# A change to a kernel

A Trainium2 kernel in Tile. Each change is traced through the code before it is run; then its result is given, and at the end why.

## The inputs

From the reference program:

~~~python
D_MODEL = 1024
BATCH = 1
SEQ = 512
DEPTH = 2
N_MIXERS = 4
RMS_EPS = 1e-6
LN_EPS = 1e-5
NEG_INF = -1e30
BIG = 1e9
D_FF = -(-8 * D_MODEL // (3 * 256)) * 256
CONV_WIDTH = 31
NSA_HEAD_DIM = 64
NSA_HEADS = D_MODEL // NSA_HEAD_DIM
NSA_KV_GROUPS = 4
NSA_CMP_BLOCK = 32
NSA_CMP_STRIDE = 16
NSA_SLC_BLOCK = 64
NSA_TOP_N = 16
NSA_LOCAL_BLOCKS = 2
NSA_WINDOW = 512
NSA_Q_CHUNK = 32
NSA_PROJ = NSA_HEADS * NSA_HEAD_DIM + 6 * NSA_KV_GROUPS * NSA_HEAD_DIM + 3 * NSA_HEADS
ROPE_THETA = 500000.0
ROPE_DIMS = NSA_HEAD_DIM // 4
S5_GROUP = 16
S5_STATE = 64
S5_N_GROUPS = D_MODEL // S5_GROUP
POOL_WINDOWS = (2, 4, 8, 16)
POOL_GROUP = D_MODEL // len(POOL_WINDOWS)
kernel_name = 'hybrid_conv_nsa_s5_pool_trunk'
~~~

The reference program's inputs, by name, type and shape:

~~~text
x: float32 [1, 512, 1024]
positions: int32 [512]
norm_mix: float32 [2, 1024]
norm_ffn: float32 [2, 1024]
ffn_w_in: float32 [2, 1024, 5632]
ffn_w_out: float32 [2, 2816, 1024]
conv_w_in: float32 [1, 1024, 2048]
conv_b_in: float32 [1, 2048]
conv_w_dw: float32 [1, 31, 1024]
conv_b_dw: float32 [1, 1024]
conv_ln_g: float32 [1, 1024]
conv_ln_b: float32 [1, 1024]
conv_w_out: float32 [1, 1024, 1024]
nsa_w_in: float32 [1, 1024, 2608]
nsa_q_gain: float32 [1, 64]
nsa_k_gain: float32 [1, 3, 64]
nsa_cmp_pos: float32 [1, 2, 32, 64]
nsa_cmp_w1: float32 [1, 2, 2048, 64]
nsa_cmp_b1: float32 [1, 2, 64]
nsa_cmp_w2: float32 [1, 2, 64, 64]
nsa_w_out: float32 [1, 1024, 1024]
s5_lam_re: float32 [0, 64, 64]
s5_lam_im: float32 [0, 64, 64]
s5_log_step: float32 [0, 64]
s5_b_re: float32 [0, 64, 64, 16]
s5_b_im: float32 [0, 64, 64, 16]
s5_c_re: float32 [0, 64, 16, 64]
s5_c_im: float32 [0, 64, 16, 64]
s5_d: float32 [0, 1024]
s5_w_glu: float32 [0, 1024, 2048]
s5_b_glu: float32 [0, 2048]
pool_w: float32 [0, 4, 256, 256]
pool_scale: float32 [0, 1024]
~~~

## The kernel

This version passes the check below. Parts that the changes do not touch are left out, as marked.

~~~python
import math
from contextlib import ExitStack
import numpy as np
import concourse.bass as bass
import concourse.tile as tile
from concourse import mybir
from concourse._compat import with_exitstack
F32 = mybir.dt.float32
F32R = mybir.dt.float32r
BF16 = mybir.dt.bfloat16
I32 = mybir.dt.int32
AF = mybir.ActivationFunctionType
ALU = mybir.AluOpType
AX = mybir.AxisListType
PSUM = bass.MemoryType.PSUM
P = 128
T = 512
D = 1024
NK = 8
FF = 2816
NF = 22
DH = 64
TAPS = 31
NCMP = 31
NEG = -1e30
RMS_EPS = 1e-6
LN_EPS = 1e-5
SCALE = DH ** -0.5
NGRP = 4
REP = 4
VW = 448
V_NM0, V_NF0, V_NM1, V_NF1 = 0, 8, 16, 24
V_BA, V_BG, V_BDW, V_LNG, V_LNB = 32, 40, 48, 56, 64
V_QG, V_QGP, V_KG, V_KGP = 72, 73, 74, 77
V_CB = 80
V_INVF, V_SGN, V_ISR, V_NISR = 82, 83, 84, 85
V_BDW2 = 86
NVEC = V_BDW2 + 16
C_ID = 0
C_CADD = 128
C_CMUL = C_CADD + 256
NCST = C_CMUL + 128
N_MASK = 0
N_VM = 128
N_SEL = N_VM + 256
N_E = N_SEL + 72
NNSA = N_E + 768
DVE_CONV = (0, 1, 2, 3)
POOL_CONV = (4,)
PE_CONV = (5, 6, 7)
BAND_BUFS = 3
def _two_pi_pieces():
    rest, out = 2.0 * math.pi, []
    for _ in range(4):
        e = math.floor(math.log2(rest))
        q = 2.0 ** (e - 4)
        piece = math.floor(rest / q) * q
        out.append(piece)
        rest -= piece
    out.append(float(np.float32(rest)))
    return out
@with_exitstack
def trunk(ctx: ExitStack, tc: tile.TileContext, A, out):
    nc = tc.nc
    cst = ctx.enter_context(tc.tile_pool(name="cst", bufs=1))
    xp = ctx.enter_context(tc.tile_pool(name="xp", bufs=1))
    wp = ctx.enter_context(tc.tile_pool(name="wp", bufs=3))
    tp = ctx.enter_context(tc.tile_pool(name="tp", bufs=2))
    hx = [ExitStack()]
    hps = [hx[0].enter_context(tc.tile_pool(name="hp", bufs=1))]
    cnt = [0]
    def nm(s):
        cnt[0] += 1
        return f"{s}_{cnt[0]}"
    units = []
    def add(name, i, cols):
        units.append((A[name][i], cols))
    for i in range(8):
        add("cw_s", i, 512)
    for i in range(12):
        add("cw_in", i, 1024)
    for i in range(8):
        add("cw_out", i, 1024)
    def add_ffn(l):
        for i in range(4):
            add("fw_s", l * 4 + i, 1024)
        for i in range(40):
            add("fw_in", l * 40 + i, 1024)
        for m in range(8):
            for i in range(2):
                add("fw_o8", l * 16 + m * 2 + i, 1024)
            add("fw_o6", l * 8 + m, 768)
    add_ffn(0)
    for i in range(4):
        add("nw_s", i, 1024)
    for i in range(4):
        add("nw_k", i, 1024)
    for i in range(8):
        add("nw_q", i, 1024)
    for i in range(4):
        add("nw_v3", i, 840)
        if i % 2:
            add("nw_v2", i // 2, 560)
    for i in range(8):
        add("nw_o", i, 1024)
    add_ffn(1)
    raws, split = {}, {}
    state = {"next": 0}
    def w_dma(i):
        if i in raws or i >= len(units):
            return
        ap, cols = units[i]
        t = wp.tile([P, 1024], F32, tag="wr", name=f"wr{i}")
        nc.sync.dma_start(t[:, :cols], ap)
        raws[i] = t
    def w_split(i):
        if i in split or i >= len(units):
            return
        w_dma(i)
        cols = units[i][1]
        r = raws[i]
        hi = wp.tile([P, 1024], F32R, tag="wh", name=f"wh{i}", bufs=2)
        lo = wp.tile([P, 1024], F32R, tag="wl", name=f"wl{i}", bufs=2)
        nc.scalar.activation(hi[:, :cols], r[:, :cols], AF.Copy)
        nc.vector.tensor_tensor(lo[:, :cols], r[:, :cols], hi[:, :cols], ALU.subtract)
        split[i] = (hi, lo)
    def next_w(look=1):
        i = state["next"]
        state["next"] += 1
        for k in range(i, i + look + 1):
            w_split(k)
        for k in range(i, i + look + 3):
            w_dma(k)
        return split[i]
    vec = cst.tile([P, NVEC], F32, name="vec")
    nc.sync.dma_start(vec, A["vec"])
    x = [xp.tile([P, T], F32, tag=f"x{m}", name=f"x{m}") for m in range(NK)]
    for m in range(NK):
        nc.sync.dma_start(x[m], A["xT"][m])
        if m < 3:
            w_dma(m)
    wdw = cst.tile([P, NK * TAPS], F32, name="wdw")
    nc.gpsimd.dma_start(wdw, A["wdw"])
    cc = cst.tile([P, NCST], F32, name="cc")
    nc.gpsimd.dma_start(cc, A["cc"])
    ident = cc[:, C_ID:C_ID + 128]
    def v(col, n=1):
        return vec[:, col:col + n]
    ones1 = cst.tile([P, 1], F32, name="ones1")
    nc.gpsimd.memset(ones1, 1.0 / D)
    onesb = cst.tile([P, P], F32, name="onesb")
    nc.gpsimd.memset(onesb, 1.0 / D)
    halfpi = cst.tile([P, 1], F32, name="halfpi")
    nc.gpsimd.memset(halfpi, math.pi / 2)
    def mm3(ps, wh, wl, xh, xl, first, last):
        nc.tensor.matmul(ps, wh, xh, start=first, stop=False)
        nc.tensor.matmul(ps, wh, xl, start=False, stop=False)
        nc.tensor.matmul(ps, wl, xh, start=False, stop=last)
    def rsqrt(pool, a, rows, n, tag):
        y = pool.tile([rows, n], F32, tag=tag + "y", name=nm("rsy"), bufs=1)
        t = pool.tile([rows, n], F32, tag=tag + "t", name=nm("rst"), bufs=1)
        nc.vector.tensor_scalar(t.bitcast(I32), a.bitcast(I32), 1, None, ALU.logical_shift_right)
        nc.vector.tensor_scalar(y.bitcast(I32), t.bitcast(I32), -1.0, float(0x5F3759DF), ALU.mult, ALU.add)
        for _ in range(3):
            nc.vector.scalar_tensor_tensor(t, y, -0.5, y, ALU.mult, ALU.mult)
            nc.vector.tensor_tensor(t, t, a, ALU.mult)
            nc.vector.scalar_tensor_tensor(y, t, 1.5, y, ALU.add, ALU.mult)
        return y
    hh, hl = [None] * NK, [None] * NK
    def split_x(m, gcol):
        hh[m] = hps[0].tile([P, T], F32R, tag=f"hh{m}", name=nm(f"hh{m}"))
        hl[m] = hps[0].tile([P, T], F32R, tag=f"hl{m}", name=nm(f"hl{m}"))
        g = v(gcol + m)
        nc.scalar.activation(hh[m], x[m], AF.Copy, scale=g)
        nc.vector.scalar_tensor_tensor(hl[m], x[m], g, hh[m], ALU.mult, ALU.subtract)
    def sum_x(m, acc):
        if m == 0:
            nc.scalar.activation(acc, x[m], AF.Square)
        else:
            sq = tp.tile([P, T], F32, tag="sq", name=nm("sq"))
            nc.scalar.activation(sq, x[m], AF.Square)
            nc.gpsimd.tensor_tensor(acc, acc, sq, ALU.add)
    def finish_x(m, gcol, acc):
        split_x(m, gcol)
        sum_x(m, acc)
    def new_acc():
        return tp.tile([P, T], F32, tag="acc", name=nm("acc"), bufs=1)
    def norm_R(acc, pool, tag):
        ps = pool.tile([P, T], F32, tag=tag, name=nm("ssq"))
        for t in range(4):
            nc.tensor.matmul(ps[:, t:t + 1], acc[:, t * P:(t + 1) * P], ones1, start=True, stop=True)
        a = tp.tile([P, 4], F32, tag="ra", name=nm("ra"))
        nc.vector.tensor_scalar(a, ps[:, :4], RMS_EPS, None, ALU.add)
        r = rsqrt(tp, a, P, 4, "rs4")
        ps2 = pool.tile([P, T], F32, tag=tag, name=nm("rbc"))
        for t in range(4):
            nc.tensor.matmul(ps2[:, t * P:(t + 1) * P], r[:, t:t + 1].to_broadcast([P, P]), ident,
                             start=True, stop=True)
        R = tp.tile([P, T], F32, tag="Rb", name=nm("Rb"), bufs=1)
        nc.scalar.activation(R, ps2, AF.Copy)
        return r, R
    def proj_start(pool, tag):
        pss = [pool.tile([P, T], F32, tag=tag, name=nm("pp")) for _ in range(4)]
        for i in range(4):
            wh, wl = next_w()
            for k2 in range(2):
                k = 2 * i + k2
                for m in range(4):
                    c = slice(k2 * T + m * P, k2 * T + (m + 1) * P)
                    mm3(pss[m], wh[:, c], wl[:, c], hh[k], hl[k], k == 0, k == NK - 1)
        return pss
    def proj_tile(pool, tag):
        ps = pool.tile([P, T], F32, tag=tag, name=nm("pp"))
        wh, wl = next_w()
        for k in range(NK):
            c = slice(k * P, (k + 1) * P)
            mm3(ps, wh[:, c], wl[:, c], hh[k], hl[k], k == 0, k == NK - 1)
        return ps
    def conv_module():
        acc = new_acc()
        with ExitStack() as cx:
            cp = cx.enter_context(tc.tile_pool(name="cp", bufs=1, side="right"))
            ct = cx.enter_context(tc.tile_pool(name="ct", bufs=2, side="right"))
            px = ExitStack()
            pm = px.enter_context(tc.tile_pool(name="pm", bufs=4, space=PSUM))
            pc = px.enter_context(tc.tile_pool(name="pc", bufs=2, space=PSUM))
            pe = px.enter_context(tc.tile_pool(name="pe", bufs=1, space=PSUM))
            pa = px.enter_context(tc.tile_pool(name="pa", bufs=1, space=PSUM))
            pss = [pm.tile([P, T], F32, tag="pm", name=nm("pp")) for _ in range(4)]
            for k in range(NK):
                split_x(k, V_NM0)
                wh, wl = next_w()
                for m in range(4):
                    c = slice(m * P, (m + 1) * P)
                    mm3(pss[m], wh[:, c], wl[:, c], hh[k], hl[k], k == 0, k == NK - 1)
                if k >= 2:
                    sum_x(k - 2, acc)
            sum_x(6, acc)
            sum_x(7, acc)
            u = [cp.tile([P, 32 + T], F32, tag=f"u{i}", name=f"u{i}") for i in range(NK)]
            for i in range(NK):
                nc.gpsimd.memset(u[i][:, :32], 0.0)
            vch = [t[:, 32:] for t in u]
            vt = [None] * NK
            npe = len(PE_CONV)
            wtab = cp.tile([P, npe, 2, 32], F32, name="wtab")
            nc.gpsimd.dma_start(wtab, A["wtab"])
            i64 = cp.tile([P, 64], F32, name="i64")
            nc.gpsimd.dma_start(i64, A["i64"])
            wth = cp.tile([P, npe, 2, 32], F32R, name="wth")
            wtl = cp.tile([P, npe, 2, 32], F32R, name="wtl")
            nc.scalar.activation(wth, wtab, AF.Copy)
            nc.vector.tensor_tensor(wtl, wtab, wth, ALU.subtract)
            band = {}
            def make_band(j, g):
                b = []
                for s, w in ((0, wth), (1, wtl)):
                    t = cp.tile([P, 32, 64], F32R, tag=f"bd{s}", bufs=BAND_BUFS, name=f"bd{j}{g}{s}")
                    nc.gpsimd.tensor_tensor(
                        t, i64[:, None, :].to_broadcast([P, 32, 64]),
                        w[:, j, g, :].unsqueeze(2).to_broadcast([P, 32, 64]), ALU.mult)
                    b.append(t)
                band[j, g] = b
            _, R = norm_R(acc, pa, "pa")
            for n in range(BAND_BUFS):
                make_band(n // 2, n % 2)
            def glu(i, pA, pG):
                gr = ct.tile([P, T], F32, tag="A", bufs=3, name=f"gr{i}")
                nc.vector.tensor_tensor(gr, pG, R, ALU.mult)
                nc.scalar.activation(gr, gr, AF.Sigmoid, bias=v(V_BG + i))
                ar = ct.tile([P, T], F32, tag="B", bufs=3, name=f"ar{i}")
                nc.vector.tensor_tensor(ar, pA, R, ALU.mult)
                if i in PE_CONV:
                    dst = u[i][:, 32:].rearrange("p (two t) -> p t two", two=2)
                    ar, gr = (z.rearrange("p (t two) -> p t two", two=2) for z in (ar, gr))
                else:
                    dst = u[i][:, 32:]
                nc.vector.scalar_tensor_tensor(dst, ar, v(V_BA + i), gr, ALU.add, ALU.mult)
            def wtap(i, j):
                return wdw[:, i * TAPS + j:i * TAPS + j + 1]
            def conv_dve(chs, copy):
                cs = [pc.tile([P, T], F32, tag="pc", name=f"cv{i}") for i in chs]
                for c, i in zip(cs, chs):
                    nc.vector.tensor_scalar(c, u[i][:, 2:2 + T], wtap(i, 0), v(V_BDW + i), ALU.mult, ALU.add)
                for j in range(1, TAPS):
                    for c, i in zip(cs, chs):
                        nc.vector.scalar_tensor_tensor(c, u[i][:, 2 + j:2 + j + T], wtap(i, j), c,
                                                       ALU.mult, ALU.add)
                for c, i in zip(cs, chs):
                    vt[i] = c
                    if copy:
                        nc.scalar.activation(vch[i], c, AF.Copy)
                        vt[i] = vch[i]
            def conv_pool(i):
                c = cp.tile([P, T], F32, tag=f"cq{i}", name=f"cq{i}")
                nc.gpsimd.tensor_scalar(c, u[i][:, 2:2 + T], wtap(i, 0), v(V_BDW + i), ALU.mult, ALU.add)
                for j in range(1, TAPS):
                    t = ct.tile([P, T], F32, tag="ptap", bufs=3, name=nm("ptap"))
                    nc.scalar.activation(t, u[i][:, 2 + j:2 + j + T], AF.Copy, scale=wtap(i, j))
                    nc.gpsimd.tensor_tensor(c, c, t, ALU.add)
                vt[i] = c
            def conv_pe_load(j, i):
                ups = []
                for g in range(2):
                    f = cp.tile([P, 272], F32, tag=f"uf{g}", name=f"uf{i}{g}")
                    nc.gpsimd.memset(f[:, :16], 0.0)
                    for par in range(2):
                        nc.sync.dma_start(f[par * 64:par * 64 + 64, 16:],
                                          u[i][g * 64:g * 64 + 64, 32 + 256 * par:288 + 256 * par])
                    h_ = cp.tile([P, 272], F32R, tag=f"uh{g}", name=f"uh{i}{g}")
                    l_ = cp.tile([P, 272], F32R, tag=f"ul{g}", name=f"ul{i}{g}")
                    nc.scalar.activation(h_, f, AF.Copy)
                    nc.vector.tensor_tensor(l_, f, h_, ALU.subtract)
                    ups.append((h_, l_))
                return ups
            def conv_pe(j, i, ups):
                ps = pe.tile([P, 2, 256], F32, tag="pe", name=f"cpe{i}")
                for g in range(2):
                    bh, bl = band[j, g]
                    uh, ul = ups[g]
                    for s in range(16):
                        a = slice(16 - s, 272 - s)
                        m = slice(2 * s, 2 * s + 2)
                        mm3(ps[:, g, :], bh[:, m, :].rearrange("p a b -> p (a b)"),
                            bl[:, m, :].rearrange("p a b -> p (a b)"), uh[:, a], ul[:, a], s == 0, s == 15)
                    n = 2 * j + g + BAND_BUFS
                    if n < 2 * npe:
                        make_band(n // 2, n % 2)
                ce = ct.tile([P, 2, 256], F32, tag="B", bufs=3, name=f"ce{i}")
                for g in range(2):
                    nc.scalar.activation(ce[:, g, :], ps[:, g, :], AF.Identity, bias=v(V_BDW2 + 2 * i + g))
                c = cp.tile([P, 2, 256], F32, tag=f"c{j}", name=f"c{i}")
                for g in range(2):
                    for par in range(2):
                        nc.sync.dma_start(c[g * 64:g * 64 + 64, par, :], ce[par * 64:par * 64 + 64, g, :])
                vt[i] = c
            sh, st = {}, {}
            def ln_shift(chs):
                ps = pa.tile([P, T], F32, tag="pa", name="shift")
                for n, i in enumerate(chs):
                    nc.tensor.matmul(ps, onesb, vt[i], start=n == 0, stop=n == len(chs) - 1)
                s = ct.tile([P, T], F32, tag="s", name="s", bufs=1)
                nc.scalar.activation(s, ps, AF.Copy, scale=float(D / (128 * len(chs))))
                sh["s"] = s
            def ln_stat(i, first, last):
                if first:
                    st["m"] = pm.tile([P, T], F32, tag="pm", name="lnm")
                    st["q"] = pm.tile([P, T], F32, tag="pm", name="lnq")
                s = sh["s"]
                if i in PE_CONV:
                    nc.vector.tensor_tensor(vch[i].rearrange("p (t two) -> p two t", two=2), vt[i],
                                            s.rearrange("p (t two) -> p two t", two=2), ALU.subtract)
                else:
                    nc.vector.tensor_tensor(vch[i], vt[i], s, ALU.subtract)
                sq = ct.tile([P, T], F32, tag="A", bufs=3, name=f"lsq{i}")
                nc.scalar.activation(sq, vch[i], AF.Square)
                nc.tensor.matmul(st["m"], onesb, vch[i], start=first, stop=last)
                nc.tensor.matmul(st["q"], onesb, sq, start=first, stop=last)
            glu(0, pss[0], pss[1])
            glu(1, pss[2], pss[3])
            ups = {}
            for i in range(2, NK):
                pA = proj_tile(pm, "pm")
                pG = proj_tile(pm, "pm")
                glu(i, pA, pG)
                if i in PE_CONV:
# ... lines 367 to 370 left out
            conv_pe(npe - 1, PE_CONV[-1], ups[npe - 1])
            conv_dve(DVE_CONV[:2], True)
            for i in POOL_CONV:
                conv_pool(i)
            ln_shift(DVE_CONV[:2])
            order = DVE_CONV[:2] + POOL_CONV + PE_CONV
            for n, i in enumerate(order):
                ln_stat(i, n == 0, False)
            conv_dve(DVE_CONV[2:], False)
            for n, i in enumerate(DVE_CONV[2:]):
                ln_stat(i, False, n == len(DVE_CONV) - 3)
            mean = ct.tile([P, T], F32, tag="mean", name="mean", bufs=1)
            nc.scalar.activation(mean, st["m"], AF.Copy)
            m2 = ct.tile([P, T], F32, tag="B", name="m2", bufs=3)
            nc.scalar.activation(m2, st["m"], AF.Square)
            var = ct.tile([P, T], F32, tag="var", name="var", bufs=1)
# ... lines 387 to 390 left out
            po = cx.enter_context(tc.tile_pool(name="po", bufs=8, space=PSUM))
            for i in range(NK):
                nc.vector.tensor_tensor(vch[i], vch[i], mean, ALU.subtract)
                nc.vector.tensor_tensor(vch[i], vch[i], rs, ALU.mult)
                y = ct.tile([P, T], F32, tag="A", bufs=3, name=f"lny{i}")
                nc.scalar.activation(y, vch[i], AF.Silu, scale=v(V_LNG + i), bias=v(V_LNB + i))
                h_ = hps[0].tile([P, T], F32R, tag=f"hh{i}", name=f"ah{i}")
                l_ = hps[0].tile([P, T], F32R, tag=f"hl{i}", name=f"al{i}")
                nc.scalar.activation(h_, y, AF.Copy)
                nc.vector.tensor_tensor(l_, y, h_, ALU.subtract)
                if i == 0:
                    pss = [po.tile([P, T], F32, tag="po", name=nm("po")) for _ in range(NK)]
                wh, wl = next_w()
                for m in range(NK):
                    c = slice(m * P, (m + 1) * P)
                    mm3(pss[m], wh[:, c], wl[:, c], h_, l_, i == 0, i == NK - 1)
            acc = new_acc()
            for m in range(NK):
                nc.vector.tensor_tensor(x[m], x[m], pss[m], ALU.add)
                finish_x(m, V_NF0, acc)
        return acc
    def ffn(acc, gnext):
        with ExitStack() as cx:
            fp = cx.enter_context(tc.tile_pool(name="fp", bufs=1, side="right"))
            ft = cx.enter_context(tc.tile_pool(name="ft", bufs=2, side="right"))
            pm = cx.enter_context(tc.tile_pool(name="fpm", bufs=6, space=PSUM))
            pa = cx.enter_context(tc.tile_pool(name="fpa", bufs=2, space=PSUM))
            pss = proj_start(pm, "pm")
            _, R = norm_R(acc, pa, "pa")
            ah, al = [], []
            def act(f, pG, pU):
                g = ft.tile([P, T], F32, tag="g", name=nm("g"))
                nc.vector.tensor_tensor(g, pG, R, ALU.mult)
                nc.scalar.activation(g, g, AF.Silu)
                y = ft.tile([P, T], F32, tag="y", name=nm("y"))
                nc.vector.tensor_tensor(y, pU, R, ALU.mult)
                nc.vector.tensor_tensor(y, y, g, ALU.mult)
                h_ = fp.tile([P, T], F32R, tag=f"ah{f}", name=nm("ah"))
                l_ = fp.tile([P, T], F32R, tag=f"al{f}", name=nm("al"))
                nc.scalar.activation(h_, y, AF.Copy)
                nc.vector.tensor_tensor(l_, y, h_, ALU.subtract)
                ah.append(h_)
# ... lines 433 to 435 left out
            for f in range(2, NF):
                pG = proj_tile(pm, "pm")
                pU = proj_tile(pm, "pm")
                act(f, pG, pU)
            acc = new_acc() if gnext is not None else None
            for m in range(NK):
                ps = pm.tile([P, T], F32, tag="pm", name=nm("fo"))
# ... lines 443 to 448 left out
                nc.vector.tensor_tensor(x[m], x[m], ps, ALU.add)
                if gnext is not None:
                    finish_x(m, gnext, acc)
                else:
                    nc.sync.dma_start(out[m], x[m])
        return acc
    def rope_tables():
        cosT = cst.tile([P, T], F32, name="cosT")
        sinT = cst.tile([P, T], F32, name="sinT")
        pos = tp.tile([P, T], I32, tag="sq", name="pos")
        nc.gpsimd.dma_start(pos, A["positions"].partition_broadcast(P))
        pf = tp.tile([P, T], F32, tag="sq", name="posf")
        n = tp.tile([P, T], F32, tag="sq", name="ropen")
        g = nc.vector
        g.tensor_copy(pf, pos)
        g.tensor_scalar(pf, pf, v(V_INVF), None, ALU.mult)
        big = 1.5 * 2.0 ** 23
        g.tensor_scalar(n, pf, 1.0 / (2.0 * math.pi), big, ALU.mult, ALU.add)
        g.tensor_scalar(n, n, -big, None, ALU.add)
        for c in _two_pi_pieces():
            g.scalar_tensor_tensor(pf, n, -c, pf, ALU.mult, ALU.add)
# ... lines 470 to 472 left out
        nc.scalar.activation(n, pf, AF.Abs)
        nc.scalar.activation(cosT, n, AF.Sin, bias=halfpi, scale=-1.0)
        g.tensor_scalar(sinT, sinT, v(V_SGN), None, ALU.mult)
        g.tensor_scalar(cosT, cosT, v(V_ISR), v(V_NISR), ALU.mult, ALU.add)
        return cosT, sinT
    def nsa(acc, cosT, sinT, gnext):
        cx = ExitStack()
        def pool(cxx, name, bufs, **kw):
            return cxx.enter_context(tc.tile_pool(name=name, bufs=bufs, **kw))
        ap_ = pool(cx, "ap", 1, side="right")
        idb = ap_.tile([P, P], BF16, name="idb")
        nc.scalar.activation(idb, ident, AF.Copy)
        mskb = ap_.tile([P, P], BF16, name="mskb")
        kst, klo, kcb, vcb = {}, {}, [], {}
        rot_n = [0]
        def consts(p, n, nc_):
            z = p.tile([P, NNSA], F32, name=nm("cn"))
            nc.gpsimd.dma_start(z, A["cn"])
            selr = p.tile([P, 6, 12], F32R, name=nm("selr"))
            nc.scalar.activation(selr, z[:, N_SEL:N_SEL + 72].rearrange("p (a b) -> p a b", a=6), AF.Copy)
            er = p.tile([n, nc_, P], F32R, name=nm("er"))
            nc.scalar.activation(er, z[:n, N_E:N_E + nc_ * P].rearrange("p (a b) -> p a b", a=nc_), AF.Copy)
            rots = []
            for i in range(2):
                r_ = p.tile([P, T], F32, name=nm("rot"))
                nc.gpsimd.memset(r_, 0.0)
                rots.append(r_)
            return dict(z=z, selr=selr, er=er, rots=rots, p=p)
        def qk_sums(C, q, c, n, ps, first, last):
            sq = C["p"].tile([P, T], F32, tag="qsq", name=nm("qsq"))
            nc.scalar.activation(sq, q, AF.Square)
            sh_ = C["p"].tile([P, T], F32R, tag="qsh", name=nm("qsh"))
            sl_ = C["p"].tile([P, T], F32R, tag="qsl", name=nm("qsl"))
            nc.scalar.activation(sh_, sq, AF.Copy)
            nc.vector.tensor_tensor(sl_, sq, sh_, ALU.subtract)
            nc.tensor.matmul(ps[:n], C["selr"][:, c, :n], sh_, start=first, stop=False)
            nc.tensor.matmul(ps[:n], C["selr"][:, c, :n], sl_, start=False, stop=last)
        def qk_rs(C, ps, n):
            a = C["p"].tile([n, T], F32, tag="qa", name=nm("qa"))
            nc.vector.tensor_scalar(a, ps[:n], RMS_EPS, None, ALU.add)
            y = rsqrt(C["p"], a, n, T, "qr")
            yh = C["p"].tile([n, T], F32R, tag="qyh", name=nm("qyh"))
            yl = C["p"].tile([n, T], F32R, tag="qyl", name=nm("qyl"))
            nc.scalar.activation(yh, y, AF.Copy)
            nc.vector.tensor_tensor(yl, y, yh, ALU.subtract)
            return yh, yl
        def qk_gain(C, q, gc):
            nc.scalar.activation(q, q, AF.Copy, scale=v(gc))
            rot = C["rots"][rot_n[0] % len(C["rots"])]
            rot_n[0] += 1
            for b in (0, 64):
                nc.sync.dma_start(rot[b:b + 8], q[b + 8:b + 16])
                nc.sync.dma_start(rot[b + 8:b + 16], q[b:b + 8])
            t1 = C["p"].tile([P, T], F32, tag="t1", name=nm("t1"))
            nc.gpsimd.tensor_tensor(t1, rot, sinT, ALU.mult)
            nc.vector.tensor_tensor(q, q, cosT, ALU.mult)
            nc.vector.tensor_tensor(q, q, t1, ALU.add)
        def qk_norm(C, q, c, n, y, dst, pp, tag):
            bc = pp.tile([P, T], F32, tag=tag, name=nm("bc"))
            nc.tensor.matmul(bc, C["er"][:n, c, :], y[0], start=True, stop=False)
            nc.tensor.matmul(bc, C["er"][:n, c, :], y[1], start=False, stop=True)
            if dst is None:
                nc.vector.tensor_tensor(q, q, bc, ALU.mult)
            else:
                d, s = dst
                nc.vector.tensor_tensor(d, s(q), s(bc), ALU.mult)
# ... lines 539 to 543 left out
        kp = pool(sx, "kp", 1, side="right")
        w1 = {}
        for c in range(2):
            for hf in range(2):
                t = kp.tile([P, 16, P], F32, tag="w1", name=f"w1_{c}{hf}", bufs=2)
                nc.gpsimd.memset(t, 0.0)
                for par in range(2):
                    nc.gpsimd.dma_start(t[par * 64:par * 64 + 64, :, par * 64:par * 64 + 64],
                                        A["cw1"][c][:, 16 * hf:16 * hf + 16])
                w1[c, hf] = t
        kr = []
        for c in range(2):
            t = kp.tile([P, 2, 16, 34], F32, name=f"kr{c}")
            for a in range(2):
                nc.gpsimd.dma_start(t[:, a, :, 0], A["cpos"][:, c, :16])
                nc.gpsimd.dma_start(t[:, a, :, 33], A["cpos"][:, c, 16:])
            kr.append(t)
        C = consts(kp, 12, 6)
        nc.scalar.activation(mskb, C["z"][:, N_MASK:N_MASK + 128], AF.Copy)
        w2 = kp.tile([P, 2, P], F32, name="w2")
        nc.gpsimd.memset(w2, 0.0)
        for c in range(2):
            for par in range(2):
                nc.gpsimd.dma_start(w2[par * 64:par * 64 + 64, c, par * 64:par * 64 + 64], A["cw2"][c])
        pss = proj_start(px, "px")
        rt, R = norm_R(acc, p2, "p2")
        def to_cmp(c, a):
            return kr[c][:, a, :, 1:33].rearrange("p q n -> p n q")
        def seq16(t):
            return t.rearrange("p (n q) -> p n q", q=16)
        ks, oT = [], []
        box = {}
        def k_tile(c):
            br, a = divmod(c, 2)
            ps = pss[c] if c < 2 else proj_tile(px, "px")
            q = ap_.tile([P, T], F32, tag=f"kst{c}", name=nm("kraw"))
            nc.vector.tensor_tensor(q, ps, R, ALU.mult)
            ks.append(q)
            if c == 0:
                box["k"] = p2.tile([P, T], F32, tag="p2", name="ksq")
            qk_sums(C, q, c, 12, box["k"], c == 0, c == 5)
            qk_gain(C, q, V_KG + br)
        def q_tile(j):
            ps = proj_tile(px, "px")
            q = op.tile([P, T], F32, tag=f"o{j}", name=nm("qraw"))
            nc.vector.tensor_tensor(q, ps, R, ALU.mult)
            oT.append(q)
        def q_sums(p):
            ps = p2.tile([P, T], F32, tag="p2", name=nm("psq"))
            for jj in range(2):
                qk_sums(C, oT[2 * p + jj], jj, 4, ps, jj == 0, jj == 1)
            for jj in range(2):
                qk_gain(C, oT[2 * p + jj], V_QG)
            box[p] = qk_rs(C, ps, 4)
        def q_norm(p):
            for jj in range(2):
                qk_norm(C, oT[2 * p + jj], jj, 4, box[p], None, p2, "p2")
        def k_stack(c):
            br, a = divmod(c, 2)
            k = ks[c]
            kl = ap_.tile([P, T], F32R, name=f"kl{br}{a}")
            klo[br, a] = kl
            k2s = []
            for par in range(2):
                hs = slice(par * 64, par * 64 + 64)
                k2 = kp.tile([P, T], F32, tag="k2", name=nm("k2"), bufs=2)
# ... lines 610 to 612 left out
            for par in range(2):
                hs = slice(par * 64, par * 64 + 64)
                tag = f"kst{c}" if par else f"ks{br}{a}"
                t = ap_.tile([P, T], F32R, tag=tag, name=nm("kst"))
                nc.scalar.activation(t, k2s[par], AF.Copy)
                nc.vector.tensor_tensor(kl[hs], k2s[par][hs], t[hs], ALU.subtract)
                kst[br, 2 * a + par] = t
        def cmp_mlp(c):
            pA = p2.tile([P, 2, 32], F32, tag="p2", name=nm("pA"))
            pB = p2.tile([P, 2, 32], F32, tag="p2", name=nm("pB"))
# ... lines 623 to 626 left out
            hb = kp.tile([P, 2, 32], F32, name=f"hb{c}")
            nc.vector.tensor_copy(hb, pB)
            hid = kp.tile([P, 2, 32], F32, name=f"hid{c}")
            nc.gpsimd.memset(hid, 0.0)
            cb = kp.tile([P, 1], F32, name=f"cb{c}")
            nc.vector.tensor_tensor(cb, pA[:, 0, 0:1], hb[:, 0, 31:32], ALU.add)
# ... lines 633 to 635 left out
            t = kp.tile([P, 2, 31], F32, name=f"gt{c}")
            nc.vector.tensor_tensor(t, hv, hv, ALU.mult)
            nc.vector.tensor_scalar(t, t, 0.044715, 1.0, ALU.mult, ALU.add)
            nc.vector.tensor_tensor(t, t, hv, ALU.mult)
            nc.scalar.activation(t, t, AF.Tanh, scale=math.sqrt(2.0 / math.pi))
            nc.vector.tensor_scalar(t, t, 1.0, 0.5, ALU.add, ALU.mult)
            nc.vector.tensor_tensor(hv, hv, t, ALU.mult)
            box["hid", c] = hid
        def cmp_out(c):
            hid = box["hid", c]
            for a in range(2):
                pk = p2.tile([P, P], F32, tag="p2", name=nm("pk"))
                if c == 0:
                    nc.tensor.matmul(pk[:, :32], w2[:, 0, :], hid[:, a, :], start=True, stop=True)
                    kc = ap_.tile([P, 64], F32, name=f"kcb{a}")
                    nc.gpsimd.memset(kc, 0.0)
                    for par in range(2):
                        nc.vector.tensor_copy(kc[par * 64:par * 64 + 64, par * 32:par * 32 + 32],
                                              pk[par * 64:par * 64 + 64, :32])
                    kcb.append(kc)
                else:
                    h4 = kp.tile([P, 4, 32], F32, tag="h4", name=nm("h4"))
                    nc.vector.tensor_copy(h4, hid[:, a:a + 1, :].to_broadcast([P, 4, 32]))
                    nc.tensor.matmul(pk, h4.rearrange("p r n -> p (r n)"), w2[:, 1, :], start=True, stop=True)
                    for jj in range(2):
                        vm = kp.tile([P, P], F32, tag="vm", name=nm("vm"))
                        nc.vector.tensor_tensor(vm, pk, C["z"][:, N_VM + jj * 128:N_VM + jj * 128 + 128], ALU.mult)
                        vch_ = ap_.tile([P, P], F32R, name=f"vch{a}{jj}")
                        vcl_ = ap_.tile([P, P], F32R, name=f"vcl{a}{jj}")
                        nc.scalar.activation(vch_, vm, AF.Copy)
                        nc.vector.tensor_tensor(vcl_, vm, vch_, ALU.subtract)
                        vcb[a, jj] = (vch_, vcl_)
# ... lines 668 to 676 left out
        for c in range(6):
            qk_norm(C, ks[c], c, 12, box["ky"], None if c > 1 else (to_cmp(0, c), seq16), p2, "p2")
        q_sums(0)
        for c in range(2, 6):
# ... lines 681 to 702 left out
        for br in (1, 2):
            vh[br] = av.tile([P, 4 * VW + 64], F32R, name=f"vh{br}")
            vl[br] = av.tile([P, 4 * VW + 64], F32R, name=f"vl{br}")
            vf[br] = av.tile([P, VW + 64], F32, name=f"vf{br}")
            nc.gpsimd.memset(vh[br].bitcast(F32), 0.0)
            nc.gpsimd.memset(vl[br].bitcast(F32), 0.0)
            nc.gpsimd.memset(vf[br], 0.0)
        gates = av.tile([P, 4, 48], F32, name="gates")
        nrt = av.tile([P, 4], F32, name="nrt")
        nc.vector.tensor_scalar(nrt, rt, -1.0, None, ALU.mult)
        def vview(z, t):
            return z[:, VW * t:VW * t + 512].rearrange("p (g d) -> p g d", g=4)[:, :, :64]
        for hf in range(2):
            br = 1 + hf
            pst = [px.tile([P, 280], F32, tag="px", name=nm("pv")) for _ in range(4)]
# ... lines 718 to 728 left out
            for t in range(4):
                ps = pst[t]
                src = ps[:, :256].rearrange("p (g d) -> p g d", g=4)
                r1 = rt[:, t:t + 1]
                nc.scalar.activation(vview(vh[br], t), src, AF.Copy, scale=r1)
                nc.vector.scalar_tensor_tensor(vview(vl[br], t), src, r1, vview(vh[br], t), ALU.mult, ALU.subtract)
                if t == 3:
                    nc.scalar.activation(vview(vf[br], 0), src, AF.Copy, scale=r1)
                nc.scalar.activation(gates[:, t, hf * 24:hf * 24 + 24], ps[:, 256:], AF.Copy,
                                     scale=nrt[:, t:t + 1])
        g2 = gates.rearrange("p a b -> p (a b)")
        nc.vector.tensor_scalar(g2, g2, 80.0, None, ALU.min)
        nc.scalar.activation(g2, g2, AF.Exp)
        nc.vector.tensor_scalar(g2, g2, 1.0, None, ALU.add)
        nc.vector.reciprocal(g2, g2)
        hx[0].close()
# ... lines 745 to 753 left out
        def q_pair(p):
            a = p // 2
            sc = qp.tile([P, 4, 2, 64], F32, tag="sc", name=nm("sc"), bufs=1)
            def stacks(jj):
                j = 2 * p + jj
                q = oT[j]
                for par in range(2):
                    hs = slice(par * 64, par * 64 + 64)
                    ls = slice(64 - par * 64, 128 - par * 64)
                    q2 = qp.tile([P, T], F32, tag="q2", name=nm("q2"))
                    for half in range(2):
                        nc.sync.dma_start(q2[half * 64:half * 64 + 64], q[hs])
                    S = qp.tile([P, T], F32R, tag=f"S{par}", name=nm("St"), bufs=3)
                    nc.scalar.activation(S, q2, AF.Copy)
                    nc.vector.tensor_tensor(S[ls], q2[ls], S[ls], ALU.subtract)
                    qst[j, par] = S
            def scores(jj):
                q = oT[2 * p + jj]
                ps = pm.tile([P, 4, 64], F32, tag="pm", name=nm("psc"))
                for t in range(4):
                    nc.tensor.matmul(ps[:, t, :], q[:, t * P:(t + 1) * P], kcb[a], start=True, stop=True)
                nc.vector.scalar_tensor_tensor(
                    sc[:, :, jj, :], ps, SCALE,
                    cc[:, C_CADD:C_CADD + 256].rearrange("p (t n) -> p t n", t=4), ALU.mult, ALU.add)
            def soft():
                s3 = sc.rearrange("p t j (h n) -> p (t j h) n", h=2)
                m = qp.tile([P, 16], F32, tag="cm", name=nm("cm"))
                nc.vector.tensor_reduce(m, s3, AX.X, ALU.max)
                nc.vector.tensor_tensor(s3, s3, m.unsqueeze(2).to_broadcast([P, 16, 32]), ALU.subtract)
                sf = sc.rearrange("p t j n -> p (t j n)")
                nc.scalar.activation(sf, sf, AF.Exp)
                s5 = sc.rearrange("p t j (h n) -> p t (j h) n", h=2)
                nc.vector.tensor_tensor(
                    s5, s5, cc[:, C_CMUL:C_CMUL + 128].rearrange("p (t n) -> p t n", t=4)
                    .unsqueeze(2).to_broadcast([P, 4, 4, 32]), ALU.mult)
                l = qp.tile([P, 16], F32, tag="cl", name=nm("cl"))
                nc.vector.tensor_reduce(l, s3, AX.X, ALU.add)
                nc.vector.tensor_scalar(l, l, 0.5, None, ALU.max)
                nc.vector.reciprocal(l, l)
                r0 = 2 * (p % 2)
                gv = gates[:, :, 8 * a:8 * a + 8].rearrange("p t (h r) -> p t r h", h=2)[:, :, r0:r0 + 2, :]
                lv = l.rearrange("p (t j h) -> p t j h", t=4, j=2)
                nc.vector.tensor_tensor(lv, lv, gv, ALU.mult)
                nc.vector.tensor_tensor(s3, s3, l.unsqueeze(2).to_broadcast([P, 16, 32]), ALU.mult)
            def trans():
                pt = pm.tile([P, T], F32, tag="pm", name=nm("pct"))
                for t in range(4):
                    nc.tensor.transpose(pt[:, t * P:(t + 1) * P], sc[:, t].rearrange("p j n -> p (j n)"), ident)
                ph = q3.tile([P, T], F32R, tag="pch", name=nm("pch"))
                pl = q3.tile([P, T], F32R, tag="pcl", name=nm("pcl"))
                nc.scalar.activation(ph, pt, AF.Copy)
                nc.vector.tensor_tensor(pl, pt, ph, ALU.subtract)
                pcT[p] = (ph, pl)
            return [lambda: stacks(0), lambda: scores(0), lambda: scores(1), soft, trans, lambda: stacks(1)]
        def stage1(j, par, br):
# ... lines 809 to 814 left out
            Pm = q3.tile([P, 1280], F32, tag="Pm", name=nm("Pm"))
            mx = qp.tile([P, 4], F32, tag="mx", name=nm("mx"))
            sm = qp.tile([P, 4], F32, tag="sm", name=nm("sm"))
            for t in range(4):
# ... lines 819 to 821 left out
                ps = pS.tile([P, T], F32, tag="S", name=nm("S"))
# ... lines 823 to 825 left out
                nc.vector.tensor_reduce(mx[:, t:t + 1], ps[:, :w], AX.X, ALU.max)
                nc.vector.tensor_scalar(mx[:, t:t + 1], mx[:, t:t + 1], -SCALE, None, ALU.mult)
                o = P * t * (t + 1) // 2
                nc.scalar.activation(Pm[:, o:o + w], ps[:, :w], AF.Exp, bias=mx[:, t:t + 1], scale=SCALE,
                                     accum_out=sm[:, t:t + 1])
            nc.vector.reciprocal(sm, sm)
            for t in range(4):
                w = P * (t + 1)
                o = P * t * (t + 1) // 2
                nc.gpsimd.tensor_scalar(Pm[:, o:o + w], Pm[:, o:o + w], sm[:, t:t + 1],
                                        gates[:, t, br * 16 + h:br * 16 + h + 1], ALU.mult, ALU.mult)
            return Pm
        def stage2(Pm):
            th = q3.tile([P, 1152], F32R, tag="th", name=nm("th"))
            tl = q3.tile([P, 1152], F32R, tag="tl", name=nm("tl"))
            tf = q3.tile([P, P], F32, tag="tf", name=nm("tf"))
            o2 = 0
            for kc in range(4):
                n = T - P * kc
                pt = pT.tile([P, T], F32, tag="T", name=nm("T"))
# ... lines 846 to 848 left out
                if kc < 3:
                    nc.scalar.activation(th[:, o2:o2 + n], pt[:, :n], AF.Copy)
                    nc.vector.tensor_tensor(tl[:, o2:o2 + n], pt[:, :n], th[:, o2:o2 + n], ALU.subtract)
                    o2 += n
                else:
                    nc.scalar.activation(tf, pt[:, :P], AF.Copy)
            return th, tl, tf
        ob = {}
        def stage3(j, par, br, th, tl, tf):
# ... lines 858 to 860 left out
            if first:
                ob["o"] = pO.tile([P, T], F32, tag="O", name=nm("O"))
# ... lines 863 to 875 left out
            if last:
                z = op.tile([P, T], F32, tag=f"o{j}", name=nm("o"))
                nc.scalar.activation(z, o, AF.Copy)
                oT[j] = z
        for f in q_pair(0):
# ... lines 881 to 898 left out
        with ExitStack() as sx:
            po = pool(sx, "apo", 8, space=PSUM)
            acc = new_acc()
            pss = [po.tile([P, T], F32, tag="po", name=nm("no")) for _ in range(NK)]
            for j in range(NK):
                oh = hps[0].tile([P, T], F32R, tag=f"hh{j}", name=nm("oh"))
                ol = hps[0].tile([P, T], F32R, tag=f"hl{j}", name=nm("ol"))
                nc.scalar.activation(oh, oT[j], AF.Copy)
                nc.vector.tensor_tensor(ol, oT[j], oh, ALU.subtract)
                wh, wl = next_w()
# ... lines 909 to 911 left out
            for m in range(NK):
                nc.vector.tensor_tensor(x[m], x[m], pss[m], ALU.add)
                finish_x(m, gnext, acc)
        cx.close()
        return acc
    acc = conv_module()
    cosT, sinT = rope_tables()
    acc = ffn(acc, V_NM1)
    acc = nsa(acc, cosT, sinT, V_NF1)
    ffn(acc, None)
    hx[0].close()
def _constants():
# ... lines 924 to 926 left out
    c[:, C_ID:C_ID + 128] = np.eye(P)
    z[:, N_MASK:N_MASK + 128] = np.where(p[None, :] > p[:, None], NEG, 0.0)
    for k in range(6):
        for i in range(2):
# ... lines 931 to 933 left out
    for t in range(4):
        tok = t * P + p
        ok = (16 * n[None, :] + 31 <= tok[:, None]) & (n[None, :] < NCMP)
        c[:, C_CADD + 64 * t:C_CADD + 64 * t + 64] = np.tile(np.where(ok, 0.0, NEG), (1, 2))
        c[:, C_CMUL + 32 * t:C_CMUL + 32 * t + 32] = ok
# ... lines 939 to 942 left out
    return c, z, np.tile(np.eye(64, dtype=np.float32), (2, 1))
def _layout(a):
# ... lines 945 to 948 left out
    def cols(v):
        return v.reshape(-1, P).T
# ... lines 951 to 957 left out
    def dup(v):
        return np.concatenate([v, v])
# ... lines 960 to 975 left out
    o["vec"] = vec
    o["cc"], o["cn"], o["i64"] = _constants()
    wdw = f["conv_w_dw"][0]
    o["wdw"] = wdw.reshape(TAPS, NK, P).transpose(2, 1, 0).reshape(P, NK * TAPS)
# ... lines 980 to 990 left out
    def start_units(w):
        return w.reshape(4, 2, P, T).transpose(0, 2, 1, 3).reshape(4, P, 1024)
    def tiles(w):
        n = w.shape[1] // P
        return w.reshape(NK, P, n, P).transpose(2, 1, 0, 3).reshape(n, P, 1024)
    def pairs(w, half):
        n = half // P
        w = w.reshape(w.shape[0], 2, n, P).transpose(0, 2, 1, 3)
        return w.reshape(w.shape[0], 2 * half)
# ... lines 1000 to 1032 left out
def kernel(**inputs):
# ... lines 1034 to 1037 left out
    aps = {k: nc.dram_tensor(k, a.shape, mybir.dt.from_np(a.dtype), kind="ExternalInput").ap()
           for k, a in arrays.items()}
    out = nc.dram_tensor("outT", (NK, P, T), F32, kind="ExternalOutput").ap()
# ... lines 1041 to 1046 left out
~~~

## The check

Each version is built for the chip and then run in the instruction-level simulator with its race detector on. The run must end, and the outputs must be finite and agree with the reference within bounds. A version can fail by a data race, a semaphore race, a deadlock, NaN or inf, wrong values, a read of memory that it has not written, or a refusal by the build. The simulator fills memory that was never written with NaN and refuses most reads of bytes that still belong to an earlier tile. Tile gives a tile its slot at its first write; tiles of one tag take their slots in the order in which the code first writes them, while other ready work may be reordered; a deadlock over slots is found when the kernel is built.

## Change 1, to the kernel above

~~~diff
--- before.py
+++ after.py
@@ -62,6 +62,7 @@
 @with_exitstack
 def trunk(ctx: ExitStack, tc: tile.TileContext, A, out):
     nc = tc.nc
+    ctx.enter_context(tc.manual_schedule())
     cst = ctx.enter_context(tc.tile_pool(name="cst", bufs=1))
     xp = ctx.enter_context(tc.tile_pool(name="xp", bufs=1))
     wp = ctx.enter_context(tc.tile_pool(name="wp", bufs=3))
~~~

### Trace

1. The diff has one hunk. It adds `ctx.enter_context(tc.manual_schedule())` directly after `nc = tc.nc`, before any pool opens. No tile, shape, bank, index or tag changes. The context is on `ctx`, so it covers all of `trunk`. By its name it takes ordering away from the scheduler: instructions stay in the order in which the code writes them.

2. What does this put at stake? Dependencies between tiles always point backwards in code order, so keeping code order cannot break them. Slots differ: a first write needs a free slot, and a slot is freed only after every access of the earlier tile. If an earlier tile's last read is written later in the code than the new tile's first write, only reordering can get past it. Each tag with fewer slots than tiles needs checking.

3. Weight stream: `wr` has 3 slots, `wh` and `wl` have 2. At `next_w()` with i=0, `w_split(0)` and `w_split(1)` read raws 0 and 1, then `w_dma` runs up to unit 3. Raw 3 takes raw 0's slot, whose split is already written. At i=1, `w_split(2)` takes the `wh` slot of unit 0, whose `mm3` calls stand before this `next_w()`. A middle trip such as i=20 has the same shape, and at the end `i >= len(units)` returns. This closes for the printed callers.

4. Conv module: `pm` has 4 banks. `pss` takes all four, and `glu(0, ...)` and `glu(1, ...)` read them before the i=2 `proj_tile` writes. `pc` has 2: the first `conv_dve` copies to `vch` before the second starts. Bands: n=0,1,2 fill 3 slots; n=3 is made after the g=0 matmuls of j=0 and replaces band 0. This closes at `n = 2 * j + g + BAND_BUFS`.

5. `uf`, `uh` and `ul` have one slot each in `cp`. Does the load for j=1 stand before `conv_pe(0, ...)`? The deciding lines 367 to 370 are left out, so this stays open and is not counted.

6. Rope: `pos`, `pf` and `n` share `sq` with 2 slots. `pos` and `pf` hold both; `g.tensor_copy(pf, pos)` is the last read of `pos` and precedes the first write of `n`. This closes.

7. NSA setup: `t = kp.tile([P, 16, P], F32, tag="w1", name=f"w1_{c}{hf}", bufs=2)` runs for c=0,1 and hf=0,1, which is four tiles on two slots.
 - Trip (0,0): `nc.gpsimd.memset(t, 0.0)` takes slot 0, and two DMAs fill blocks.
 - Trip (0,1): slot 1.
 - Trip (1,0): the memset needs a slot, so `w1_00` or `w1_01` must be released.
 - Trip (1,1): the same for the other.

 Is there a reader of `w1_00` before trip (1,0)? The loop body is printed in full: memset, DMAs, `w1[c, hf] = t`. There is none. The tiles are saved for later use as compression weights; the exact reads lie in left-out lines after this loop (`cmp_mlp` is partly left out), and they cannot precede it.

8. Could the release come without those reads? A release depends on all accessors of the tile, so it comes after the later matmuls. Those need compression inputs as well: `kr` is created after the loop and filled by `nc.gpsimd.dma_start(t[:, a, :, 0], A["cpos"]...)`, on the same Pool queue behind the stuck memset. `consts`, `w2`, `proj_start` and `k_tile` also come after it. Thus memset (1,0) waits for reads that stand behind it, and those reads need Pool work behind the memset. With free scheduling the memset steps aside while other ready work passes; in code order it cannot.

9. Remaining places: `k2` has two slots, filled per `k_stack` and read in its second loop; `kst{c}` reuses the raw key's slot after `k2s` are filled. These raise nothing certain. `stage1` to `stage3` are partly left out and are not guessed at.

10. Weighing: no race is introduced, since dependency tracking is unchanged and order only becomes stricter. No operand or space changes. The fault in steps 7 and 8 does not depend on timing: tag `w1` needs a third slot while both holders have their last reads ahead in the code. The forecast is a slot deadlock found when the kernel is built. The doubt left is whether the added context really fixes code order for slot allocation.

Verdict before the run: it deadlocks (chance of passing: 7 in 100).

### Result

The version deadlocked.

~~~text
DeadlockException: Deadlock detected!
Tile wr100_4353 (needed by I-4354, InstDMACopy from kernel.py::115) is waiting for a slot of tag 'wr' of pool 'wp' (bufs=3); all of that tag's slots are held by wr97_4192, wr98_4222, wr99_4323.
Tile w1_10_4280 (needed by I-4281, InstMemset from kernel.py::550) is waiting for a slot of tag 'w1' of pool 'kp' (bufs=2); all of that tag's slots are held by w1_00_4272, w1_01_4276.
If the tiles on a line above must be live at the same time, raise bufs= for their tag or give some of them another tag.
  line 1042, in kernel: with tile.TileContext(nc) as tc:
~~~

## Trying a fix

Steps 7 and 8 of the trace found this fault: `w1_10`, needed by the memset I-4281, waits while `w1_00` and `w1_01` hold both slots. The `wr100` line likely follows from it: the split of `wr97` queues on ScalarE behind `selr`, whose `A["cn"]` load is behind that memset.

~~~diff
--- before.py
+++ after.py
@@ -545,12 +545,4 @@
         kp = pool(sx, "kp", 1, side="right")
         w1 = {}
-        for c in range(2):
-            for hf in range(2):
-                t = kp.tile([P, 16, P], F32, tag="w1", name=f"w1_{c}{hf}", bufs=2)
-                nc.gpsimd.memset(t, 0.0)
-                for par in range(2):
-                    nc.gpsimd.dma_start(t[par * 64:par * 64 + 64, :, par * 64:par * 64 + 64],
-                                        A["cw1"][c][:, 16 * hf:16 * hf + 16])
-                w1[c, hf] = t
         kr = []
         for c in range(2):
@@ -620,4 +612,11 @@
                 kst[br, 2 * a + par] = t
         def cmp_mlp(c):
+            for hf in range(2):
+                t = kp.tile([P, 16, P], F32, tag="w1", name=f"w1_{c}{hf}", bufs=2)
+                nc.gpsimd.memset(t, 0.0)
+                for par in range(2):
+                    nc.gpsimd.dma_start(t[par * 64:par * 64 + 64, :, par * 64:par * 64 + 64],
+                                        A["cw1"][c][:, 16 * hf:16 * hf + 16])
+                w1[c, hf] = t
             pA = p2.tile([P, 2, 32], F32, tag="p2", name=nm("pA"))
             pB = p2.tile([P, 2, 32], F32, tag="p2", name=nm("pB"))
~~~

Each `cmp_mlp(c)` now fills its own two tiles, and the reads of `c` = 0 likely all stand before the fills of `c` = 1, so two slots suffice. Space is unchanged, where `bufs=4` would add 16 KiB per partition. The risks are a reader of `w1` in left-out lines outside `cmp_mlp`, and a second slot cycle in the partly hidden attention pipeline, which the build had not reached. The second weighs more. Chance of passing: 77 in 100.

The patched version passed the check.

The run confirms that the four `w1` tiles fit two slots once each `cmp_mlp(c)` fills its pair, and that no second slot cycle follows; the patched version was not run on a chip. The patch cures the fault and keeps the fixed order. It gives up the early start of these loads; moving only the fills of `c` = 1 might keep half of it. Where `w1` is read was guessed from left-out lines.

## Why change 1 failed

The rule that decides the case is that a slot frees only after every accessor of its tile; it comes from the way releases are generated, and the message shows the holders still in place. The `w1` lines also stood in the passing kernel, where other ready work could be moved ahead of a memset that waited for its slot. The added context took that freedom away, likely engine by engine.

On a chip. The build stops while the instructions are being ordered, so no program exists and nothing reaches a chip.

The trace in hindsight. The forecast was right. Steps 7 and 8 decided it, and they hold. Steps 1 and 2 speak of one code order, which is too broad: `wr99` holds a slot although its first write stands after the `w1` loop in the code, so work on another engine can pass the stuck memset, and step 8's argument about the Pool queue is what closes the cycle. Step 3 examined `wr` in isolation and did not foresee that the stuck memset would also hold up a weight split, which likely explains the other line of the message. Steps 5 and 9 rested on left-out lines, and step 7 on unseen reads. The closing doubt about the added context is settled by the message. The patched version keeps that context and passes, which settles for the build the doubts about slots that steps 5 and 9 left open.

To carry over. When a change fixes instruction order, check each tag with more tiles than `bufs`: a first write that waits for a slot must not stand, on its engine, ahead of work that each of the current holders needs for its last reads, so that no slot can come free.
